# A change to a kernel

A Trainium2 kernel in raw Bass. Each change is traced through the code before it is run; then its result is given, and at the end why.

## The inputs

From the reference program:

~~~python
D_MODEL = 1024
BATCH = 1
SEQ = 512
DEPTH = 2
D_CONV = D_MODEL
CONV_WIDTH = 3
RET_HEADS = 4
RET_QK_DIM = 128
RET_V_DIM = 256
RET_QK = RET_HEADS * RET_QK_DIM
RET_V = RET_HEADS * RET_V_DIM
CHUNK = 128
ROPE_BASE = 10000.0
D_FF = 4 * D_MODEL
EPS = 1e-6
MAX_START = 1024
IN_SIZES = (D_CONV, D_CONV, D_CONV, RET_QK, RET_QK, RET_V, RET_V, D_MODEL, D_MODEL)
D_IN = 3 * D_CONV + 2 * RET_QK + 2 * RET_V + 2 * D_MODEL
DEPTH_2 = 1
MEM_LEN = 256
NSA_HEADS = 8
NSA_KV_HEADS = 2
NSA_HEAD_DIM = 64
NSA_REP = NSA_HEADS // NSA_KV_HEADS
CMP_BLOCK = 32
CMP_STRIDE = 16
SEL_BLOCK = 64
N_SELECT = 16
WINDOW = 512
Q_BLOCK = 128
NSA_WIDTH = NSA_HEADS * NSA_HEAD_DIM
KV_WIDTH = NSA_KV_HEADS * NSA_HEAD_DIM
GMLP_WIDTH = 256
GMLP_GROUPS = 4
GMLP_CHUNK = 128
CONV_WIDTH_2 = 256
CONV_TAPS = 31
MIX_WIDTH = NSA_WIDTH + GMLP_WIDTH + CONV_WIDTH_2
IN_WIDTH = sum(IN_SPLITS)
XATTN_HEADS = 4
XATTN_HEAD_DIM = D_MODEL // XATTN_HEADS
D_FF_2 = 2816
FFN_CONV_TAPS = 3
NEG_INF = -1e30
def setup_inputs(seed=0):
    out = dict(first_inputs(seed))
    for name, value in second_inputs(seed + 1).items():
        if name != "x":
            out[name + "_2"] = value
    return out
def setup_inputs(seed=0):
    import zlib
    import numpy as np
    out = dict(_drawn_inputs(seed))
    spreads = {}
    factors = {'ret_norm': 6.43,
     'mix_norm_g_2': 3.499,
     'gmlp_ln_g_2': 8.0,
     'gmlp_ln_b_2': 8.0,
     'gmlp_bs_2': 8.0,
     'conv_dw_b_2': 3.565,
     'conv_ln_g_2': 6.051,
     'conv_ln_b_2': 7.83,
     'mix_out_g_2': 3.609,
     'xattn_norm_g_2': 8.0,
     'mem_norm_g_2': 8.0,
     'ffn_norm_g_2': 4.938,
     'ffn_dw_b_2': 4.994,
     'final_norm_g_2': 2.913}
    for name, (base, spread) in spreads.items():
        noise = np.random.default_rng([zlib.crc32(name.encode()), seed]).standard_normal(out[name].shape)
        drawn = base * np.exp(spread * noise) if base else spread * noise
        out[name] = __import__('jax').numpy.asarray(drawn.astype(out[name].dtype))
    for name, factor in factors.items():
        out[name] = (out[name] * factor).astype(out[name].dtype)
    return out
~~~

## The kernel

This version passes the check below. Parts that the changes do not touch are left out, as marked.

~~~python
from contextlib import ExitStack
import numpy as np
import concourse.bass as bass
from concourse import mybir
F32 = mybir.dt.float32
F32R = mybir.dt.float32r
I32 = mybir.dt.int32
BF16 = mybir.dt.bfloat16
ALU = mybir.AluOpType
ACT = mybir.ActivationFunctionType
AX = mybir.AxisListType.X
P = 128
T = 512
# ... lines 14 to 19 left out
EPS = 1e-6
# ... lines 21 to 37 left out
TAPS, FFN_TAPS = 31, 3
# ... lines 39 to 49 left out
Z_KW = Z_TOK + len(TOK_K)
Z_Q = Z_KW + 1
TOK0 = KV0 + 4 * P
Z_COLS = ([ZC0, ZC0 + 2 * P, ZC0 + P, ZC0 + 3 * P, KV0, KV0 + P, ZG0 + 2 * P, ZG0 + 3 * P, ZG0, ZG0 + P, KV0 + 2 * P]
          + [TOK0] * len(TOK_K) + [KV0 + 3 * P] + [i * P for i in range(4)])
NZ = len(Z_COLS)
MK = U2 + NZ
MV = MK + KB
OUT = MV + KB
XQ = OUT + KB
XO = XQ + KB
FFN = XO + KB
GROUPS = [(0, 8), (8, 8), (16, FB - 16)]
UPG = [FFN, FFN + 16, FFN + 40]
DNG = [FFN + 32, FFN + 52, FFN + 60]
U_END = FFN + 68
UP_UNITS = [(UPG[n] + 2 * i + side, b0 + i, side, n, i) for n, (b0, n_b) in enumerate(GROUPS) for i in range(n_b) for side in range(2)]
LAST_F = 4
LATE_BLOCKS = [(0, 2), (2, 4), (4, 6), (6, 8)]
LAST_PARTS = [(DNG[2] + LAST_F + n, LAST_F + n % LAST_F, n // LAST_F) for n in range(2 * (KB - LAST_F))]
ITS = [(c, rp) for c in reversed(range(NC)) for rp in range(REP // 2)]
STEPS2 = [(it, b, c, rp) for it, (c, rp) in enumerate(ITS) for b in range(2)]
N_STEPS = len(STEPS2)
# ... lines 73 to 78 stand in the diff
PART_ORDER = [4, 5, 6, 7, 0, 1, 2, 3]
TINY = 1e-30
V1_GAINS2, V1_CONV = 0, 7 * KB
V1_RET = V1_CONV + 3 * LAYERS * KB
V1_FREQ = V1_RET + LAYERS * KB
V1_GAINS = V1_FREQ + 5
V1_END = V1_GAINS + 2 * LAYERS * KB
V2_FFN = 2 * (TAPS + 3)
V2_PE = V2_FFN + 2 * FB * (FFN_TAPS + 1)
V2_END = V2_PE + 2 * CMP_BLOCK
C1_LOADS, C2_LOADS = 4, 15
NEG = -1e30
GAMMA_P = [float(np.float32((1.0 - 2.0 ** (-5 - h)) ** P)) for h in range(HEADS)]
DECAY_END = HEADS * 2 * P + HEADS
def layer_stack_kernel(nc, d, out):
    ctx = ExitStack()
    with ctx:
        def sb(name, shape, dt=F32):
            return ctx.enter_context(nc.sbuf_tensor(name, shape, dt))
        def sem(name):
            return ctx.enter_context(nc.semaphore(name))
        x = sb("x", [P, KB * T])
        raw = [sb(f"raw{i}", [P, KB, P]) for i in range(2)]
        wh = [sb(f"wh{i}", [P, KB, P], F32R) for i in range(4)]
        wl = [sb(f"wl{i}", [P, KB, P], F32R) for i in range(4)]
        with nc.sbuf_tensor("a_f32", [P, 2 * KB * T], F32) as a_f32:
            af = a_f32
        ah, al = sb("ah", [P, KB * T], F32R), sb("al", [P, KB * T], F32R)
        with nc.sbuf_tensor("b_f32", [P, 2 * KB * T], F32) as b_f32:
            bf = b_f32
        bh, bl = sb("bh", [P, KB * T], F32R), sb("bl", [P, KB * T], F32R)
        with nc.sbuf_tensor("c_f32", [P, 2 * KB * T], F32) as c_f32:
            cf = c_f32
        ch, cl = sb("ch", [P, KB * T], F32R), sb("cl", [P, KB * T], F32R)
        d1, d2 = sb("d1", [P, KB * T]), sb("d2", [P, KB * T])
# ... lines 114 to 116 left out
        hp = [sb(f"hp{i}", [P, TAPS - 1 + T]) for i in range(2)]
        ln_rows = sb("ln_rows", [P, 2, DV])
        diag = sb("diag", [P, P])
        diag_b = diag[:].bitcast(BF16).rearrange("p (i k) -> p i k", i=2)
        tril = sb("tril", [P, P])
        cmp_add, cmp_keep = sb("cmp_add", [P, NC, N_CMP]), sb("cmp_keep", [P, NC, N_CMP])
        k_cmp = sb("k_cmp", [P, N_CMP])
        v_cmp = sb("v_cmp", [P, 2, P])
        cmp_hid = [sb(f"cmp_hid{i}", [P, N_CMP]) for i in range(2)]
        cmp_w2 = [sb(f"cmp_w2{i}", [P, HD]) for i in range(2)]
        gates = sb("gates", [P, NC, GATES])
        vectors2 = sb("vectors2", [P, V2_END])
        row = sb("row", [P, 8, REP])
        row_cmp = sb("row_cmp", [P, 2, NSA_HEADS * NC])
        gm_bias = sb("gm_bias", [P, 2, P])
        bn = sb("bn", [P, NC, 6])
        mv = sb("mv", [P, NC, 2])
        mem_ms = sb("mem_ms", [P, 2])
        rstd = sb("rstd", [P, T])
        tmp = [sb(f"tmp{i}", [P, T]) for i in range(2)]
        tmp2 = sb("tmp2", [P, T])
        ident = sb("ident", [P, P])
        mean_d = sb("mean_d", [P, P])
        mean_v = sb("mean_v", [P, P])
        vectors1 = sb("vectors1", [P, V1_END + 2 * KB])
        eps = sb("eps", [P, 2])
        rstd_tok = sb("rstd_tok", [P, NC])
        v_sum = sb("v_sum", [P, HEADS, NC])
# ... lines 145 to 191 left out
        part_r = [d1[:, i * T:(i + 1) * T] for i in range(3)]
        part_acc = [d1[:, (3 + i) * T:(4 + i) * T] for i in range(3)]
# ... lines 194 to 236 left out
        o_sq_hi, o_sq_lo = sem("o_sq_hi"), sem("o_sq_lo")
        o_sq, var_done, o_std, y_done = sem("o_sq"), sem("var_done"), sem("o_std"), sem("y_done")
        vec2_in, c1_in, c2_in, mem_in = sem("vec2_in"), sem("c1_in"), sem("c2_in"), sem("mem_in")
        win_done, att_v, z_act, gate_tok, gate_act = sem("win_done"), sem("att_v"), sem("z_act"), sem("gate_tok"), sem("gate_act")
        cmp_mm, cmp_gelu, cmp_out = sem("cmp_mm"), sem("cmp_gelu"), sem("cmp_out")
        gm_in, gm_factor, gm_normed, mem_rec = sem("gm_in"), sem("gm_factor"), sem("gm_normed"), sem("mem_rec")
        gm_tr, gm_var, gm_std, gm_ready, ws_ready, mix_mm, mixed = (sem("gm_tr"), sem("gm_var"), sem("gm_std"), sem("gm_ready"),
                                                             sem("ws_ready"), sem("mix_mm"), sem("mixed"))
        mem_sq, mem_rms, mem_scaled, mem_tr, mem_hi, mem_lo = (sem("mem_sq"), sem("mem_rms"), sem("mem_scaled"), sem("mem_tr"),
                                                               sem("mem_hi"), sem("mem_lo"))
        s_att, s_cmp, shift_att, shift_cmp = sem("s_att"), sem("s_cmp"), sem("shift_att"), sem("shift_cmp")
        exp_att, exp_cmp, p_ready, pc_ready = sem("exp_att"), sem("exp_cmp"), sem("p_ready"), sem("pc_ready")
        t_att, pt_ready, o_att, o_taken = sem("t_att"), sem("pt_ready"), sem("o_att"), sem("o_taken")
        cv_sum, cv_mean, cv_sqs, cv_var, cv_std, cv_n, cv_y = (sem(n) for n in ("cv_sum", "cv_mean", "cv_sqs", "cv_var", "cv_std", "cv_n", "cv_y"))
        part_src, part_sqd, part_sum, part_ms, part_std = (sem(n) for n in ("part_src", "part_sqd", "part_sum", "part_ms", "part_std"))
        src2 = sem("src2")
        mean_out = sem("mean_out")
        w_att, p_act = sem("w_att"), sem("p_act")
        v_hi, v_lo, xt_lo = sem("v_hi"), sem("v_lo"), sem("xt_lo")
        xs_mm, xs_shift, x_exp, xp_ready, xt_mm, xt_copy, xo_mm = (sem(n) for n in (
            "xs_mm", "xs_shift", "x_exp", "xp_ready", "xt_mm", "xt_copy", "xo_mm"))
        ffn_src, ffn_tap, ffn_pre, ffn_silu = sem("ffn_src"), sem("ffn_tap"), sem("ffn_pre"), sem("ffn_silu")
        gained, rstd_half, fin_x = sem("gained"), sem("rstd_half"), [sem(f"fin_x{i}") for i in range(2)]
# ... lines 260 to 265 stand in the diff
        def x_part(k0, k1, at):
            return x[:].rearrange("p (k t) -> p k t", k=KB)[:, k0:k1, at:at + P]
        def half_blk(t, k, half):
            return t[:, k * T + half * T // 2:k * T + (half + 1) * T // 2]
        def blk(t, f):
            return t[:, bass.ds(f * T, T)]
        def units(eng, n, body):
            with eng.Fori(0, n // 4) as i:
                for j in range(4):
                    body(i * 4 + j, j)
        @block.sync
        def _(sp):
            w_in = d["w_in"].rearrange("l (k p) f -> p (l k) f", p=P)
            w_sq = {n: d[n].rearrange("l (k p) f -> p (l k) f", p=P) for n in ("w_conv_out", "w_ret_out", "w_o", "w_up", "w_down")}
            x_src = d["x"].rearrange("(k p) t -> p k t", p=P)
            x_dst = x[:].rearrange("p (k t) -> p k t", k=KB)
            def load_x(i):
                sp.dma_start(x_dst[:, 2 * i:2 * i + 2], x_src[:, 2 * i:2 * i + 2]).then_inc(x_in[i], 16)
            for l in range(LAYERS):
                for f in range(KB):
                    if l or f > 1:
                        sp.wait_ge(w_lo, l * UNITS + VV + f + 1)
                    k, col = l * KB + f % 4 * 2, W_IN_COL[VV] + f // 4 * T
# ... lines 289 to 295 left out
                def load(first, src, k0, col, n=KB):
                    def body(f, j):
                        u = l * UNITS + first + f
                        sp.wait_ge(w_lo, u + 1)
                        sp.dma_start(raw[j % 2][:], src[:, bass.ds(k0, KB), bass.ds(f * P + col, P)]).then_inc(raw_in[j % 2], 16)
                    units(sp, n, body)
# ... lines 302 to 352 left out
            load_units(MK, KB, v2["wk_2"], 0)
# ... lines 354 to 356 left out
                sp.dma_start(four_k(raw[u % 2]), v2["wv_2"][:, k:k + 4, col:col + MEM]).then_inc(raw_in[u % 2], 16)
            for first, name in ((OUT, "w_out_2"), (XQ, "wq_2"), (XO, "wo_2")):
                load_units(first, KB, v2[name], 0)
            def load_pairs(u0, b0, n):
                with sp.Fori(0, n // 2) as i:
                    for j in range(4):
                        u = u0 + j
                        sp.wait_ge(w_lo, i * 4 + (u + 1))
                        sp.dma_start(raw[u % 2][:], v2["up_2"][:, :, bass.ds(i * (2 * P) + ((j % 2) * F2 + (b0 + j // 2) * P), P)]).then_inc(raw_in[u % 2], 16)
            def load_down(u0, b0, n):
                with sp.Fori(0, 2) as i:
                    for j in range(4):
                        u = u0 + j
                        sp.wait_ge(w_lo, i * 4 + (u + 1))
                        sp.dma_start(raw[u % 2][:, 0:n], v2["down_2"][:, b0:b0 + n, bass.ds(i * (4 * P) + j * P, P)]).then_inc(raw_in[u % 2], 16)
            load_pairs(UPG[0], *GROUPS[0])
            load_pairs(UPG[1], *GROUPS[1])
            load_down(DNG[0], *GROUPS[0])
            load_pairs(UPG[2], *GROUPS[2])
            load_down(DNG[1], *GROUPS[1])
            load_down(DNG[2], *GROUPS[2])
        @block.gpsimd
# ... lines 379 to 384 stand in the diff
            def body(u, j):
                pool.wait_ge(w_hi, u + 1)
# ... lines 387 to 393 stand in the diff
            pool.wait_ge(rstd_half, 1)
            for k in range(KB):
                early = half_blk(x, k, 0)
                pool.tensor_tensor(early, early, rstd[:, 0:T // 2], ALU.mult).then_inc(fin_x[0], 1)
            pool.wait_ge(gained, LAST_F + len(LAST_PARTS))
            pool.wait_ge(rstd_half, 2)
            for k0, k1 in LATE_BLOCKS:
                mid = x_part(k0, k1, T // 2)
                pool.tensor_tensor(mid, mid, rstd[:, T // 2:T // 2 + P].unsqueeze(1).broadcast_to([P, k1 - k0, P]), ALU.mult).then_inc(fin_mid, 1)
        @block.scalar
        def _(act):
            act.dma_start(vectors1[:, 0:V1_END], d["vectors1"]).then_inc(vec_in, 16)
            act.sem_inc(gate_done, 2)
            act.wait_ge(ones_set, 1)
            act.activation(mv[:, 0, 0:1], mean_d[:, 0:1], ACT.Copy).then_inc(table_in, 1)
            def split_w(u, j):
                act.wait_ge(raw_in[j % 2], 16 * 1 + (u - j % 2) * 8)
                act.activation(wh[j][:], raw[j % 2][:], ACT.Copy).then_inc(w_hi, 1)
            def split_norm(src, g, k):
                act.activation(blk(ah if g[0] == "a" else bh, k), src, ACT.Copy, scale=g[1]).then_inc(in_hi, 1)
                act.activation(sq, src, ACT.Square).then_inc(sq_done, 1)
            def first_split(k):
# ... lines 416 to 436 left out
            def sqrt_ms(n, dst=rstd[:], src=stat_ps, bias=eps[:, 0:1]):
                act.wait_ge(ssq_mm, n)
                act.activation(dst, src, ACT.Sqrt, bias=bias).then_inc(std_done, 1)
            for l in range(LAYERS):
# ... lines 441 to 448 left out
                def only_ahead(first, n=KB):
                    units(act, n, lambda f, j: ahead(first, f, j))
# ... lines 451 to 455 left out
                for f in range(KB):
# ... lines 457 to 459 left out
                    elif f == 3:
# ... lines 461 to 464 left out
                    elif f == 4:
# ... lines 466 to 473 left out
                units(act, KB, conv_units)
# ... lines 475 to 479 left out
                def hi_units(first, src0, dst, dst_from=None):
                    def body(f, j):
                        ahead(first, f, j)
                        act.wait_ge(in_src, l * LAYER_SRC + src0 + f + 1)
                        act.activation(blk(dst, f), tmp2[:], ACT.Copy).then_inc(in_hi, 1)
                    units(act, KB, body)
                hi_units(CB, 0, bh)
                for h in range(HEADS):
                    for f in (2 * h, 2 * h + 1):
                        ahead(G, f, f % 4)
                        if f % 2 == 0 and h:
                            act.wait_ge(var_done, l * HEADS + h)
                            act.activation(o_sum, stat_ps, ACT.Sqrt, bias=eps[:, 0:1]).then_inc(o_std, 1)
                        elif f % 2 and h + 1 < HEADS:
# ... lines 494 to 505 left out
                act.activation(o_sum, stat_ps, ACT.Sqrt, bias=eps[:, 0:1]).then_inc(o_std, 1)
# ... lines 507 to 511 left out
                units(act, KB, ga_units)
# ... lines 513 to 518 left out
                units(act, KB, gb_units)
                hi_units(RET, 8, ah)
                def norm_units(first, dst, gain):
                    def body(f, j):
                        ahead(first, f, j)
                        act.wait_ge(evac, u0 + first + f + 3)
                        split_norm(blk(x, f), (dst, gains[:, bass.ds(l * 2 + gain, 1), bass.ds(f, 1)].rearrange("p a b -> p (a b)")), f)
                    units(act, KB, body)
# ... lines 527 to 536 left out
            sqrt_ms(LAYERS * 2 + 1, src=aux[:, 2], bias=eps[:, 1:2])
            sqrt_ms(LAYERS * 2 + 2, dst=rstd_x)
            def ahead2(u):
                act.wait_ge(mm, u + 1)
                if u + 4 < U_END:
                    split_w(u + 4, u % 4)
            def loop_ahead(u0, n, body=None):
                with act.Fori(0, n // 4) as i:
                    for j in range(4):
# ... lines 546 to 550 left out
                        if body:
                            body(i * 4 + j, j)
# ... lines 553 to 557 left out
            act.activation(mem_ms[:], mem_ms[:], ACT.Sqrt, scale=1.0 / D, bias=eps[:, 0:1]).then_inc(mem_rms, 1)
# ... lines 559 to 600 left out
            act.activation(mv[:, :, 1], mv[:, :, 1], ACT.Sqrt, bias=eps[:, 0:1]).then_inc(gm_std, 1)
            for f in range(3):
                ahead2(U2 + Z_Q + f)
                if f == 0:
                    act.wait_ge(gm_factor, 1)
                    for c in range(NC):
                        act.activation(v_ln[:, c], v_ln[:, c], ACT.Identity, scale=mv[:, c, 1:2], bias=mv[:, c, 0:1]).then_inc(gm_normed, 1)
            def exp_head(k, h):
                it, b, c, rp = STEPS2[k]
                nk = (c + 1) * P
                act.wait_ge(shift_att, 2 * k + h // 2 + 1)
                act.activation(p_buf(k)[:, h, 0:nk], aux[:, h, 0:nk], ACT.Exp, bias=row[:, 4 * b, h:h + 1],
                               accum_out=row[:, 4 * b + 1, h:h + 1]).then_inc(exp_att, 1)
            def take_turn(k, n):
                j = TURNS.index((k, n))
                act.wait_ge(t_att, j + 1)
                it = STEPS2[k][0]
                dst, end = (tmp[it % 2], P) if n < 0 else (pt_att[KEY_TURNS.index((k, n)) % 4], T)
                act.activation(dst[:, 0:end], o_ps[j % 2][:, 0:end], ACT.Copy).then_inc(pt_ready, 1)
            def weigh(k):
                it, b, c, rp = STEPS2[k]
                act.wait_ge(w_att, k + 1)
                for h in range(2, REP):
                    p = p_buf(k)[:, h, 0:(c + 1) * P]
                    act.activation(p, p, ACT.Copy, scale=row[:, 4 * b + 3, h:h + 1]).then_inc(p_act, 1)
            act.activation(gates[:], gates[:], ACT.Tanh, scale=0.5).then_inc(gate_act, 1)
            for h in range(REP):
                exp_head(0, h)
            ahead2(U2 + Z_Q + 3)
            act.wait_ge(mixed, 2)
# ... lines 631 to 647 stand in the diff
                    act.activation(mem_k[:, k * MEM:(k + 1) * MEM], unit_ps[0][:, (k % 2) * MEM:(k % 2 + 1) * MEM], ACT.Copy).then_inc(evac, 1)
                elif k % 2:
                    act.wait_ge(mm, MK + k + 1)
                    col = (k - KB) // 2 * MEM
                    for m in range(2):
                        act.activation(mem_v[:, m, col:col + MEM], unit_ps[0][:, m * MEM:(m + 1) * MEM], ACT.Copy).then_inc(evac, 1)
            def part_hi(n):
                act.wait_ge(src2, n + 1)
                act.activation(blk(ah, PART_ORDER[n]), part_x[n % 2], ACT.Copy).then_inc(in_hi, 1)
            def turns_of(k):
                return [turn for turn in TURNS if turn[0] == k]
            def nsa_squares(tokens):
                for f in range(4):
                    act.activation(part_sq[f][:, tokens], y_nsa[f][:, tokens], ACT.Square).then_inc(part_sqd, 1)
            def nsa_root(tokens, n):
                act.wait_ge(part_ms, n)
                act.activation(part_r[0][:, tokens], aux[:, 3, tokens], ACT.Sqrt, scale=D / (NSA_HEADS * HD), bias=eps[:, 0:1]).then_inc(part_std, 1)
            for k in range(N_STEPS):
                more = k + 1 < N_STEPS
                turns = turns_of(k - 1)
                for n in range(REP):
                    if n < len(turns):
# ... lines 670 to 672 left out
                    if n == 1:
                        if not more:
                            act.activation(mem_ms[:, 0:1], eps[:, 0:1], ACT.Sqrt)
# ... lines 676 to 679 left out
                ahead2(MK + k)
# ... lines 681 to 698 left out
            def norm_units2(first, gain, dst, squares):
                def body(f, j):
                    act.wait_ge(evac, f + (first + 3))
                    act.activation(blk(dst, f), blk(x, f), ACT.Copy, scale=gains2[:, gain, bass.ds(f, 1)]).then_inc(in_hi, 1)
                    act.activation(squares[j % 2], blk(x, f), ACT.Square).then_inc(sq_done, 1)
                loop_ahead(first, KB, body)
# ... lines 705 to 708 left out
            def x_exps(h):
                act.wait_ge(xs_shift, h + 1)
                s_x = aux[:, 2 * (h % 2):2 * (h % 2) + 2].rearrange("p b (c m) -> p (b c) m", m=MEM)
                for c in range(NC):
                    act.activation(x_p[:, c], s_x[:, c], ACT.Exp, scale=DV ** -0.5,
                                   bias=row[:, 0, c:c + 1], accum_out=row[:, 1, c:c + 1]).then_inc(x_exp, 1)
# ... lines 715 to 724 left out
            for f in range(KB):
# ... lines 726 to 729 left out
                elif f >= 2:
# ... lines 731 to 747 left out
            def up_units(first, end):
                for n in range(2 * first, 2 * end):
# ... lines 750 to 753 left out
                    act.activation(ffn_t[n % 4], tmp[n % 2][:], ACT.Identity, scale=ffn_taps[:, FFN_TAPS - 1, b:b + 1],
                                   bias=ffn_taps[:, FFN_TAPS, b:b + 1]).then_inc(ffn_tap, 1)
                    if side:
                        ffn_silu_of(pair)
                    elif pair > first:
# ... lines 759 to 769 left out
            act.activation(mem_ms[:, 0:1], eps[:, 0:1], ACT.Sqrt)
# ... lines 771 to 785 left out
        def _(dve):
# ... lines 787 to 818 left out
            done(dve.reciprocal(rstd[:], rstd[:]))
# ... lines 820 to 835 left out
            with dve.Fori(0, LAYERS) as l:
# ... lines 837 to 845 left out
                def loop(n, per, body):
                    with dve.Fori(0, n // 4) as i:
                        for j in range(4):
# ... lines 849 to 854 left out
                            body(i * 4 + j, j, step_done, step_wait)
# ... lines 856 to 859 left out
                def norm_factor(n):
                    dve.wait_ge(std_done, n)
                    done_l(dve.reciprocal(rstd[:], rstd[:]))
# ... lines 863 to 867 left out
                done_l(dve.tensor_tensor(by_tok, rstd[:].rearrange("p (c t) -> p c t", c=NC), ident[:].unsqueeze(1).broadcast_to([P, NC, P]), ALU.mult))
# ... lines 869 to 874 left out
                def centre(h):
# ... lines 876 to 879 left out
                    dve.tensor_tensor(head, head, v_sum[:, h].unsqueeze(2).broadcast_to([P, NC, DV]), ALU.add).then_inc(v_centred, 1)
# ... lines 881 to 912 left out
                def decay_scores(h):
                    dve.wait_ge(s_done, l * HEADS + h + 1)
                    dve.tensor_tensor(p_dec[h % 2].rearrange("p (c t) -> p c t", c=NC), aux[:, 0].rearrange("p (c t) -> p c t", c=NC),
                                      decay[:, 2 * h * P:(2 * h + 1) * P].unsqueeze(1).broadcast_to([P, NC, P]), ALU.mult).then_inc(p_done, 1)
                def states(h):
                    dve.wait_ge(kv_mm, l * HEADS + h + 1)
                    done_l(dve.tensor_copy(state(h, 1), aux[:, 2, 0:DV]))
                    done_l(dve.tensor_tensor(q_late(h), q_late(h), decay[:, (2 * h + 1) * P:(2 * h + 2) * P].unsqueeze(1).broadcast_to([P, NC - 1, P]), ALU.mult))
# ... lines 921 to 947 left out
                def head_factor(h):
                    dve.wait_ge(o_std, l * HEADS + h + 1)
                    done_l(dve.reciprocal(o_sum, o_sum))
# ... lines 951 to 982 left out
                def gate_units(first, n):
                    def body(f, j, step_done, step_wait):
                        unit_done(first, f)
                        dve.wait_ge(gate_done, l * 24 + n + f + 1)
                        dve.tensor_tensor(tmp[j % 2][:], unit_ps[j % 2][:], rstd[:], ALU.mult).then_inc(evac, 1)
                        if first == GB:
                            dve.wait_ge(in_hi, l * LAYER_SPLITS + KB + 8 + f + 1)
                            dve.tensor_tensor(blk(bl, f), blk(d2, f), blk(bh, f).bitcast(F32), ALU.subtract).then_inc(in_lo, 1)
                    return body
                ga_unit = gate_units(GA, 8)
                for f in range(KB):
                    if f == 0:
                        head_factor(HEADS - 1)
                    elif f == 1:
# ... lines 997 to 1015 left out
                def norm_units(first, dst_h, dst_l, gain, n, sq0):
# ... lines 1017 to 1019 left out
                    def body(f, j, step_done, step_wait):
                        unit_done(first, f)
                        dve.tensor_tensor(blk(x, f), unit_ps[j % 2][:], blk(x, f), ALU.add).then_inc(evac, 1)
                        dve.wait_ge(in_hi, l * LAYER_SPLITS + KB + n + f + 1)
                        dve.scalar_tensor_tensor(out=blk(dst_l, f), in0=blk(x, f), scalar=gains[:, bass.ds(l * 2 + gain, 1), bass.ds(f, 1)].rearrange("p a b -> p (a b)"),
                                                 in1=blk(dst_h, f).bitcast(F32), op0=ALU.mult, op1=ALU.subtract).then_inc(in_lo, 1)
                        dve.wait_ge(sq_done, l * 16 + KB + sq0 + f + 1)
                        step_wait()
                        if gain == 2:
                            step_done(dve.scalar_tensor_tensor(out=acc2, in0=sq, scalar=gain_sq[:, bass.ds(f, 1)], in1=acc2, op0=ALU.mult, op1=ALU.add))
                        step_done(dve.tensor_tensor(acc, acc, sq, ALU.add))
                    loop(KB, 2 if gain == 2 else 1, body)
                    wait_l()
                    if gain == 2:
                        done_l(dve.scalar_tensor_tensor(out=acc2, in0=acc, scalar=EPS, in1=acc2, op0=ALU.mult, op1=ALU.add))
# ... lines 1035 to 1038 left out
                def up_units(first, dst_h, dst_l, n):
                    def body(f, j, step_done, step_wait):
                        unit_done(first, f)
                        dve.tensor_tensor(tmp[0][:], unit_ps[j % 2][:], rstd[:], ALU.mult).then_inc(evac, 1)
                        dve.wait_ge(evac, u0 + first + f + 3)
                        dve.wait_ge(in_lo, l * LAYER_SPLITS + KB + n + f)
                        dve.scalar_tensor_tensor(out=tmp2[:], in0=tmp[0][:], scalar=0.0, in1=tmp[0][:], op0=ALU.max, op1=ALU.mult).then_inc(in_src, 1)
                        split_lo(dst_h, dst_l, f, n)
                    loop(KB, 0, body)
                def down_units(first):
                    def body(f, j, step_done, step_wait):
                        unit_done(first, f)
                        dve.tensor_tensor(blk(x, f), unit_ps[j % 2][:], blk(x, f), ALU.add).then_inc(evac, 1)
                    loop(KB, 0, body)
# ... lines 1053 to 1067 left out
            def go():
                dve.wait_ge(*last[0])
            def did(ins, s=dve_step):
                count[id(s)] = count.get(id(s), 0) + 1
                ins.then_inc(s, 1)
                last[0] = (s, count[id(s)])
# ... lines 1074 to 1079 left out
            def factor(n):
                dve.wait_ge(std_done, n)
                go()
                did(dve.reciprocal(rstd[:], rstd[:]))
# ... lines 1084 to 1108 left out
            def windows(i):
# ... lines 1110 to 1112 left out
                did(dve.tensor_tensor(cmp_win[i], win_src, cmp_pe[i].unsqueeze(2).broadcast_to([P, CMP_BLOCK, N_CMP]), ALU.add), win_done)
# ... lines 1114 to 1124 left out
            did(dve.tensor_tensor(by_tok, rstd[:].rearrange("p (c t) -> p c t", c=NC), ident[:].unsqueeze(1).broadcast_to([P, NC, P]), ALU.mult))
# ... lines 1126 to 1149 left out
            did(dve.reciprocal(mem_ms[:], mem_ms[:]), mem_rec)
# ... lines 1151 to 1157 left out
            mult(ws, ws, tril[:].unsqueeze(1).broadcast_to([P, 4, P]), ws_ready)
# ... lines 1159 to 1176 left out
            mult(gates[:], aux[:, :, 2 * P:TOK_N], rstd_tok[:].unsqueeze(2).broadcast_to([P, NC, GATES]), gate_tok)
# ... lines 1178 to 1191 left out
            did(dve.reciprocal(mv[:, :, 1], mv[:, :, 1]))
# ... lines 1193 to 1197 left out
            mult(v_ln, v_ln, ln_rows[:, 0].unsqueeze(1).broadcast_to([P, NC, DV]))
            go()
            did(dve.tensor_tensor(v_ln, v_ln, ln_rows[:, 1].unsqueeze(1).broadcast_to([P, NC, DV]), ALU.add), gm_ready)
# ... lines 1201 to 1204 left out
            for i in range(2):
                go()
                biased = tmp[1][:].rearrange("p (c t) -> p c t", c=NC)
                did(dve.tensor_tensor(biased, o_ps[i].rearrange("p (c t) -> p c t", c=NC), gm_bias[:, i].unsqueeze(1).broadcast_to([P, NC, P]), ALU.add))
# ... lines 1209 to 1216 left out
            def weigh(k):
# ... lines 1218 to 1223 left out
                did(dve.reciprocal(row[:, 4 * b + 3], row[:, 4 * b + 1]))
# ... lines 1225 to 1230 left out
            def compressed_scores():
# ... lines 1232 to 1234 left out
                for g in range(2):
                    go()
                    scores = o_ps[g].rearrange("p (c r n) -> p c r n", c=NC, n=32)[:, :, :, 0:N_CMP]
                    did(dve.tensor_tensor(cmp_of[g], scores, cmp_add[:].unsqueeze(2).broadcast_to([P, NC, REP, N_CMP]), ALU.add))
# ... lines 1239 to 1241 left out
                did(dve.tensor_tensor(p_cmp, p_cmp, row_cmp[:, 0].unsqueeze(2).broadcast_to([P, NSA_HEADS * NC, N_CMP]), ALU.subtract), shift_cmp)
            def compressed_weights():
                dve.wait_ge(exp_cmp, 1)
                by_token = p_cmp.rearrange("p (c h) n -> p c h n", c=NC)
                mult(by_token, by_token, cmp_keep[:].unsqueeze(2).broadcast_to([P, NC, NSA_HEADS, N_CMP]))
                total = row_cmp[:, 1]
                go()
                did(dve.tensor_reduce(total, p_cmp, AX, ALU.add))
                go()
                did(dve.tensor_scalar(total, total, TINY, None, ALU.max))
                go()
                did(dve.reciprocal(total, total))
                by_head = total.rearrange("p (c h) -> p c h", c=NC)
                mult(by_head, by_head, gates[:, :, 0:NSA_HEADS])
                mult(p_cmp, p_cmp, total.unsqueeze(2).broadcast_to([P, NSA_HEADS * NC, N_CMP]), pc_ready)
            shift(0, 0)
            shift(0, 1)
            some_taps(1)
            z_query(3)
            dve.wait_ge(gate_act, 1)
            go()
            did(dve.tensor_scalar(gates[:], gates[:], 0.5, 0.5, ALU.mult, ALU.add))
            def sum_of(dst, a, b, s):
# ... lines 1265 to 1280 stand in the diff
                sum_of(part_acc[2], part_sq[0], part_sq[1], s)
            def mixer_norms(k):
                if k == 2:
                    dve.wait_ge(part_sqd, 2)
                    sum_of(part_acc[1], part_sq[0], part_sq[1], part_src)
                elif k == CV_STEP - 1:
                    some_taps(2 * TAPS)
                    sum_of(part_acc[2], cv_a[0], cv_a[1], cv_sum)
                elif k == CV_STEP:
                    for i in range(2):
                        go()
                        did(dve.tensor_tensor(y_cv[i], cv_a[i], part_r[2], ALU.subtract))
                    square_sum(cv_sqs)
# ... lines 1294 to 1319 stand in the diff
                dst = d2[:, 2 * rp * T:(2 * rp + 2) * T].rearrange("p (i t) -> p i t", i=2)[:, :, c * P:(c + 1) * P]
                copy(dst, unit_ps[1][:, 0:2 * P].rearrange("p (i t) -> p i t", i=2), o_taken)
            part_of = [0] * 4 + [1] * 2 + [2] * 2
            def part_norm(n):
                k = PART_ORDER[n]
                go()
                did(dve.scalar_tensor_tensor(out=part_x[n % 2], in0=d2[:, k * T:(k + 1) * T], scalar=gains2[:, 1, k:k + 1], in1=part_r[part_of[k]],
                                             op0=ALU.mult, op1=ALU.mult), src2)
            def part_lo(n):
                k = PART_ORDER[n]
                dve.wait_ge(in_hi, IL + n + 1)
                go()
                did(dve.tensor_tensor(blk(al, k), part_x[n % 2], blk(ah, k).bitcast(F32), ALU.subtract), in_lo)
            def nsa_sums(tokens, n):
                total = part_acc[0][:, tokens]
                for f in range(1, 4):
                    dve.wait_ge(part_sqd, n + f + 1)
                    sum_of(total, total if f > 1 else part_sq[0][:, tokens], part_sq[f][:, tokens], part_src if f == 3 else dve_step)
            def nsa_factor(tokens, n):
                dve.wait_ge(part_std, n)
                go()
                did(dve.reciprocal(part_r[0][:, tokens], part_r[0][:, tokens]))
            for k, (it, b, c, rp) in enumerate(STEPS2):
                if b == 1 and it:
                    take_out(it - 1)
                if k == 0:
                    weigh(k)
                if k + 1 < N_STEPS:
                    shift(k + 1, 0)
                    shift(k + 1, 1)
                read_mean(k)
                if k == 0:
                    compressed_scores()
                else:
                    weigh(k)
                if k == 1:
                    compressed_weights()
# ... lines 1357 to 1367 stand in the diff
                    part_lo(2)
                    part_lo(3)
                mixer_norms(k)
                for n in FIRST_NORMS.get(k, ()):
                    first_norm(n)
                if k == N_STEPS - 1:
                    nsa_sums(EARLY, 2)
            nsa_factor(slice(P, 5 * P // 2), 3)
            take_out(len(ITS) - 1)
            nsa_factor(slice(5 * P // 2, T), 3)
            nsa_sums(LATE, 6)
            nsa_factor(LATE, 4)
            part_norm(4)
            for n in range(5, KB):
                part_norm(n)
                part_lo(n - 1)
            part_lo(KB - 1)
            IL += KB
            SQ += KB
            def norm_product(first, gain, il, sq_n):
                go()
                did(dve.memset(acc, 0.0))
# ... lines 1390 to 1431 left out
            def x_softmax(h):
# ... lines 1433 to 1440 left out
                did(dve.reciprocal(row[:, 3], row[:, 1]))
                mult(x_p, x_p, row[:, 3].unsqueeze(2).broadcast_to([P, NC, MEM]), xp_ready)
# ... lines 1443 to 1453 left out
            for f in range(KB):
# ... lines 1455 to 1460 left out
                elif f % 2:
# ... lines 1462 to 1499 left out
            def up_units(first, end):
                for n in range(2 * first, 2 * end):
# ... lines 1502 to 1507 left out
                    elif pair > first:
                        up_taps(n - 1)
                        up_product(pair - 1)
            def down(group, pair):
                for f in range(KB):
# ... lines 1513 to 1518 left out
                    elif f == 1:
                        up_product(pair)
                    elif f == 2:
# ... lines 1522 to 1536 left out
            def invert(half):
                dve.wait_ge(std_done, LAYERS * 2 + 5 + half)
                go()
                if half:
                    did(dve.reciprocal(rstd[:, T // 2:T // 2 + P], aux[:, 2, T // 2:T // 2 + P]), rstd_half)
                    go()
                    did(dve.reciprocal(aux[:, 2, T // 2 + P:], aux[:, 2, T // 2 + P:]))
                else:
                    did(dve.reciprocal(rstd[:, 0:T // 2], rstd[:, 0:T // 2]), rstd_half)
# ... lines 1546 to 1560 left out
            def late(n):
                return aux[:, 2, T // 2 + P:].unsqueeze(1).broadcast_to([P, n, P])
# ... lines 1563 to 1565 left out
        def _(pe):
# ... lines 1567 to 1572 left out
            with pe.Fori(0, LAYERS) as l:
# ... lines 1574 to 1585 left out
                def product(first, x_hi, x_lo, splits=None, n=KB):
                    units(pe, n, lambda f, j: unit(first, f, j, x_hi, x_lo, splits if j == 0 else None))
# ... lines 1588 to 1592 left out
                def v_unit(f, inside=None):
# ... lines 1594 to 1599 left out
                    for at, (w, v, k, c) in enumerate(steps):
# ... lines 1601 to 1609 left out
                        elif w is wh:
                            if group == 0 and (f == 0 or c == 0):
                                pe.wait_ge(in_hi, l * LAYER_SPLITS + (k0 + k + 1))
                        elif k == 0 and c == 0:
# ... lines 1614 to 1793 left out
                    last.then_inc(mem_tr, 1)
            for f in range(Z_Q, Z_Q + 3):
                z(f)
            def mem_half(f, m):
                u = MK + f
                first = f < KB or f % 2 == 0
                if m == 0:
                    pe.wait_ge(w_lo, u + 3)
                    if first:
                        pe.wait_ge(evac, u + 2)
                for n in range(4):
                    if f < KB:
                        k = 4 * m + n
                        for q, (w, v) in enumerate(((wh, memh), (wh, meml), (wl, memh))):
                            last = pe.matmul(unit_ps[0][:, (f % 2) * MEM:(f % 2 + 1) * MEM], w[u % 4][:, k], v[:, k * MEM:(k + 1) * MEM],
                                             start=(k + q == 0), stop=(k == KB - 1 and q == 2))
                    else:
                        k = (0 if first else 4) + n
                        tokens = slice(k * MEM + m * P, k * MEM + (m + 1) * P)
                        for q, (v, w) in enumerate(((memh, wh), (meml, wh), (memh, wl))):
                            last = pe.matmul(unit_ps[0][:, m * MEM:(m + 1) * MEM], v[:, tokens], four_k(w[u % 4])[:, n],
                                             start=(first and m + n + q == 0), stop=(not first and m == 1 and n == 3 and q == 2))
# ... lines 1816 to 1822 stand in the diff
                    pe.wait_ge(ready, count)
                    pe.wait_ge(evac, MK + k + 2)
                    pe.matmul(unit_ps[0][:], mean_v[:], src, start=True, stop=True).then_inc(done, 1)
            means_read = {k: n + 1 for n, k in enumerate(sorted(MEANS))}
            def query(c, r, g):
                lanes = slice(g * HD, g * HD + HD)
                return lanes, q_t[r][lanes, c * P:(c + 1) * P]
            def att_scores(k, i):
                it, b, c, rp = STEPS2[k]
                for g in range(2):
                    lanes, q = query(c, 2 * rp + i, g)
                    pe.matmul(aux[:, 2 * i + g, 0:(c + 1) * P], q, k_att[b][lanes, 0:(c + 1) * P], start=True, stop=False)
                for g in range(2):
                    pe.matmul(aux[:, 2 * i + g, c * P:(c + 1) * P], diag_b[:, 0], diag_b[:, 1], start=False, stop=True).then_inc(s_att, 1)
            def compressed_scores(n):
                for m in range(n * NC * REP // 2, (n + 1) * NC * REP // 2):
                    for g in range(2):
                        lanes, q = query(m // REP, m % REP, g)
                        last = pe.matmul(o_ps[g][:, m * 32:m * 32 + N_CMP], q, k_cmp[lanes], start=True, stop=True)
                        if m == NC * REP - 1:
                            last.then_inc(s_cmp, 1)
            def turn_block(j):
# ... lines 1845 to 1859 left out
            def block_values(j):
# ... lines 1861 to 1866 left out
                else:
                    for g in range(2):
                        lanes, cols = slice(g * HD, g * HD + HD), slice(2 * g * P, (2 * g + 2) * P)
                        pe.matmul(unit_ps[1][lanes, 0:2 * P], v_att[b][:, n, lanes], pt_att[KEY_TURNS.index((k, n)) % 4][:, cols],
# ... lines 1871 to 1902 left out
            for k in range(N_STEPS):
# ... lines 1904 to 1915 left out
                if k in means_read:
                    pe.wait_ge(mean_out, means_read[k])
# ... lines 1918 to 1934 left out
            def nsa_mean(tokens, ready):
                pe.wait_ge(part_src, ready)
                pe.matmul(aux[:, 3, tokens], mean_d[:], part_acc[0][:, tokens], start=True, stop=True).then_inc(part_ms, 1)
# ... lines 1938 to 1948 left out
            pe.wait_ge(part_std, 3)
# ... lines 1950 to 1993 left out
            for f in range(KB):
# ... lines 1995 to 1997 left out
                elif f % 2:
# ... lines 1999 to 2074 left out
def shape_constants():
# ... lines 2076 to 2080 left out
    dec = [part for g in log_gamma for part in (np.where(rel >= 0, np.exp(g * np.maximum(rel, 0)), 0.0) * P ** -0.5,
                                                np.broadcast_to(np.exp(g * (i + 1)) * P ** -0.5, (P, P)))]
# ... lines 2083 to 2140 left out
~~~

## The check

Each version is built for the chip and then run in the instruction-level simulator with its race detector on. The run must end, and the outputs must be finite and agree with the reference within bounds. A version can fail by a data race, a semaphore race, a deadlock, NaN or inf, wrong values, a read of memory that it has not written, or a refusal by the build. The simulator fills memory that was never written with NaN and refuses most reads of bytes that still belong to an earlier tile.

## Change 1, to the kernel above

~~~diff
--- before.py
+++ after.py
@@ -73,6 +73,7 @@
 TURNS = [(k, n) for k, (it, b, c, rp) in enumerate(STEPS2) for n in [*range(c + 1)] + [-1] * b]
 KEY_TURNS = [turn for turn in TURNS if turn[1] >= 0]
 GM_STEP, CV_STEP = 4, 5
+MEAN_STEPS, ROOT_STEPS = (GM_STEP, CV_STEP, CV_STEP + 1, CV_STEP + 6), (GM_STEP, CV_STEP + 1, CV_STEP + 6)
 TAPS_AT = [0, 0, 5, 6]
 GM_PARTS, CV_PARTS = 12, 13
 FIRST_NORMS = {8: (0, 1, 2, 3), 11: (4,), 12: (5,), 14: (6, 7)}
@@ -260,6 +261,7 @@
         fin_mid = sem("fin_mid")
         out_st = sem("out_st")
         dve_begun, pe_begun = sem("dve_begun"), sem("pe_begun")
+        root_arg, less_half = sem("root_arg"), sb("less_half", [P, 1])
         block = ctx.enter_context(nc.Block())
         def last_square(n):
             return half_blk(d2, max(1, n - 2 * LAST_F + 4), LAST_PARTS[n][2])
@@ -379,6 +381,7 @@
         def _(pool):
             pool.memset(eps[:, 0:1], EPS)
             pool.memset(eps[:, 1:2], EPS * EPS)
+            pool.memset(less_half[:], -0.5)
             pool.memset(mean_d[:], 1.0 / D)
             pool.memset(mean_v[:], 1.0 / DV).then_inc(ones_set, 1)
             pool.sem_inc(w_lo, 2)
@@ -387,7 +390,19 @@
                 for half in (slice(0, KB // 2), slice(KB // 2, KB)):
                     last = pool.tensor_tensor(wl[j][:, half], raw[j % 2][:, half], wh[j][:, half].bitcast(F32), ALU.subtract)
                 last.then_inc(w_lo, 1)
-            units(pool, U_END // 4 * 4, body)
+            def inverse_root(n, t, s):
+                pool.wait_ge(mean_out, MEAN_STEPS.index(n) + 1)
+                pool.tensor_scalar(t, t, EPS, None, ALU.add).then_inc(root_arg, 1)
+                pool.wait_ge(root_arg, ROOT_STEPS.index(n) + 1)
+                pool.tensor_tensor(t, t, less_half[:].broadcast_to([P, T]), ALU.pow).then_inc(s, 1)
+            ROOTS = {GM_STEP: (part_r[1], part_std), CV_STEP + 1: (part_r[2], cv_std), CV_STEP + 6: (part_r[2], part_std)}
+            alone = MK // 4 * 4
+            units(pool, alone, body)
+            for u in range(alone, alone + 20):
+                body(u, u % 4)
+                if u - MK - 4 in ROOTS:
+                    inverse_root(u - MK - 4, *ROOTS[u - MK - 4])
+            units(pool, U_END // 4 * 4 - alone - 20, lambda u, j: body(u + (alone + 20), j))
             for u in range(U_END // 4 * 4, U_END):
                 body(u, u % 4)
             pool.wait_ge(gained, KB)
@@ -631,17 +646,10 @@
             for i in range(2):
                 act.activation(part_sq[i], y_gm[i], ACT.Square).then_inc(part_sqd, 1)
             def mixer_norms(k):
-                if k == CV_STEP + 1:
-                    act.wait_ge(mean_out, 3)
-                    act.activation(part_r[2], part_r[2], ACT.Sqrt, bias=eps[:, 0:1]).then_inc(cv_std, 1)
-                    act.activation(part_r[1], part_r[1], ACT.Sqrt, bias=eps[:, 0:1]).then_inc(part_std, 1)
-                elif k == CV_STEP + 3:
+                if k == CV_STEP + 4:
                     act.wait_ge(cv_n, 1)
                     for i in range(2):
                         act.activation(part_sq[i], y_cv[i], ACT.Tanh).then_inc(cv_y, 1)
-                elif k == CV_STEP + 5:
-                    act.wait_ge(mean_out, 4)
-                    act.activation(part_r[2], part_r[2], ACT.Sqrt, bias=eps[:, 0:1]).then_inc(part_std, 1)
             def mem_copy(k):
                 if k < KB:
                     act.wait_ge(mm, MK + k + 1)
@@ -1265,16 +1273,12 @@
                 go()
                 did(dve.tensor_tensor(dst, a, b, ALU.add), s)
             MEANS = {GM_STEP: (part_ms, 1, part_r[1]), CV_STEP: (cv_mean, 1, part_r[2]), CV_STEP + 1: (cv_var, 1, part_r[2]),
-                     CV_STEP + 5: (part_ms, 2, part_r[2])}
+                     CV_STEP + 6: (part_ms, 2, part_r[2])}
             def read_mean(k):
                 if k in MEANS:
                     ready, n, dst = MEANS[k]
                     dve.wait_ge(ready, n)
                     copy(dst, unit_ps[0][:], mean_out)
-            def root_inverse(n, t):
-                dve.wait_ge(part_std, n)
-                go()
-                did(dve.reciprocal(t, t))
             def square_sum(s):
                 for i in range(2):
                     mult(part_sq[i], y_cv[i], y_cv[i])
@@ -1294,26 +1298,20 @@
                 elif k == CV_STEP + 1:
                     go()
                     did(dve.reciprocal(rstd_x, rstd_x))
-                elif k == CV_STEP + 2:
+                elif k == CV_STEP + 3:
                     dve.wait_ge(cv_std, 1)
-                    go()
-                    did(dve.reciprocal(part_r[2], part_r[2]))
                     for i in range(2):
                         mult(y_cv[i], y_cv[i], part_r[2])
                     for i in range(2):
                         go()
                         did(dve.tensor_scalar(y_cv[i], y_cv[i], conv_taps[:, TAPS + 1, i:i + 1], conv_taps[:, TAPS + 2, i:i + 1], ALU.mult, ALU.add),
                             cv_n if i else dve_step)
-                elif k == CV_STEP + 4:
+                elif k == CV_STEP + 5:
                     for i in range(2):
                         dve.wait_ge(cv_y, i + 1)
                         go()
                         did(dve.scalar_tensor_tensor(out=y_cv[i], in0=part_sq[i], scalar=1.0, in1=y_cv[i], op0=ALU.add, op1=ALU.mult))
                     square_sum(part_src)
-                elif k == CV_STEP + 5:
-                    root_inverse(1, part_r[1])
-                elif k == CV_STEP + 6:
-                    root_inverse(2, part_r[2])
             def take_out(it):
                 c, rp = ITS[it]
                 dve.wait_ge(o_att, 2 * (it + 1))
@@ -1357,11 +1355,13 @@
                 if k < len(TAPS_AT):
                     some_taps(TAPS_AT[k])
                 if k == GM_PARTS:
+                    dve.wait_ge(part_std, 1)
                     part_norm(0)
                     part_norm(1)
                 elif k == CV_PARTS:
                     part_lo(0)
                     part_lo(1)
+                    dve.wait_ge(part_std, 2)
                     part_norm(2)
                     part_norm(3)
                 elif k == CV_PARTS + 1:
@@ -1816,7 +1816,7 @@
                 if m:
                     last.then_inc(mm, 1)
             MEANS = {GM_STEP: (part_src, 1, part_acc[1], part_ms), CV_STEP: (cv_sum, 1, part_acc[2], cv_mean),
-                     CV_STEP + 1: (cv_sqs, 1, part_acc[2], cv_var), CV_STEP + 5: (part_src, 2, part_acc[2], part_ms)}
+                     CV_STEP + 1: (cv_sqs, 1, part_acc[2], cv_var), CV_STEP + 6: (part_src, 2, part_acc[2], part_ms)}
             def mixer_mean(k):
                 if k in MEANS:
                     ready, count, src, done = MEANS[k]
~~~

### Trace

1. Hunks in order.
 - Constants: `MEAN_STEPS` = (4, 5, 6, 11), `ROOT_STEPS` = (4, 6, 11).
 - New semaphore `root_arg` and new `less_half` [P,1].
 - Pool: memset of `less_half`.
 - Pool loop cut in three, with `inverse_root` on `part_r[1]` and `part_r[2]`, raising `root_arg`, `part_std` and `cv_std`.
 - ACT `mixer_norms`: three Sqrts go; the Tanh moves from step 8 to 9.
 - DVE `MEANS`: last entry moves from 10 to 11; `root_inverse` goes.
 - DVE `mixer_norms`: normalise moves 7→8 and gating 9→10; the reciprocals go.
 - DVE part norms: waits on `part_std` 1 and 2.
 - PE `MEANS`: last entry moves from 10 to 11, using `unit_ps[0]` and `evac`.

2. `less_half` and `eps`. The memset of `less_half` stands on Pool before the first `w_lo` work, and its only reader is Pool, after hundreds of units. Each Q7 core serves its own 16 partitions in both instructions, so the write and the read of a partition are on one core. The immediate `EPS` needs no buffer. The operands are SBUF fp32, so the rule that GpSimd cannot touch PSUM is kept: `part_r` is a slice of `d1`. Whether `ALU.pow` in a Pool `tensor_tensor` is accepted is something the Trainium skill does not say; nothing printed refuses it. Growth is 4 bytes per partition.

3. Pool loop coverage. `alone = MK // 4 * 4` lies in MK-3..MK. The unrolled range ends at `alone + 19`, which is at least MK+16. The roots come after units MK+8, MK+10 and MK+15, all inside it. The remaining count `U_END // 4 * 4 - alone - 20` is a multiple of 4, so `units` covers it exactly, and u = alone+20+i keeps j = u % 4. No unit is skipped or doubled.

4. Does a root hold up the weights its own input needs? The root for n = 4 stands after unit MK+8 and waits `mean_out` 1, produced at DVE step 4. PE's `mem_half` for unit MK+4 needs `w_lo` MK+7, which with the initial 2 means unit MK+4 is done. That is already past. The same spacing of four units holds for n = 6 and n = 11, so the root itself makes no cycle.

5. Semaphore counts. `mean_out`: the waits are 1, 3 and 4 for steps 4, 6 and 11, matching DVE copies at 4, 5, 6, 11. `root_arg` waits are 1, 2, 3, each following its own increment. `part_std` now has Pool for 1 and 2 and ACT for 3 and 4. ACT's `nsa_root` first waits `part_ms`; PE raises that after `part_src` from `nsa_sums(EARLY, 2)` at DVE step 15, and DVE has passed `part_std` 2 at step 13. So the Pool increments are ordered before ACT's.

6. `part_r[2]` reuse. DVE copies the mean at step 5, reads it in the subtraction, and overwrites it at step 6 with `go()` behind. Pool updates it after `mean_out` 3. The multiplies at step 8 wait `cv_std` 1. The copy at step 11 follows those on DVE and Pool has finished its earlier write. `part_r[1]` is written at step 4, and read at step 12 after `part_std` 1. The removed ACT `mean_out` waits guarded only the removed Sqrts among the printed lines.

7. Tanh and gating. `cv_n` is raised at DVE step 8, ACT uses it at its step 9, and DVE waits `cv_y` at 10. `square_sum(part_src)` at 10 makes `part_src` 2, so the PE mean, which needs `part_src` 2, can be no earlier than 11 unless DVE order changes. That source is available before DVE reaches step 11.

8. Does the mean at step 11 have `unit_ps[0]` free? `mixer_mean(k)` does `pe.wait_ge(evac, MK + k + 2)` and then writes all 512 columns of `unit_ps[0]` with `start=True`. The counts of `evac` are needed. `mem_half` for a first unit waits `evac` u+2 = MK+f+2, meaning every unit before f was evacuated; the count before unit 0 is thus MK+2. `mem_copy` adds 1 for each k < 8. For k ≥ 8 only odd k copies, adding 2.
 - k = 4: the wait is MK+6, which is units 0..3. Met.
 - k = 5, 6: MK+7 and MK+8. Met likewise.
 - Old k = 10: MK+12 = units 0..7 (8) plus the pair 8, 9 (2) plus MK+2. Met, and the bank is empty.
 - New k = 11: MK+13. After pair 8, 9 the count is MK+12. The next increments come from `mem_copy(11)`.

9. What does `mem_copy(11)` need? `act.wait_ge(mm, MK + k + 1)` = `mm` MK+12, raised by the `if m:` branch of `mem_half(11, 1)`. Units 10 and 11 form one accumulation: `first` is true for 10 and false for 11, and unit 11 stops it at m = 1, n = 3. So unit 10 leaves a partial sum in `unit_ps[0]` with no evacuation before unit 11.

10. Where on PE does `mixer_mean(11)` stand relative to unit 11? The call itself is in left-out lines, so the order is worked out from what must hold for steps 4 to 6. At k = 4 the wait MK+6 does not cover unit 4's evacuation, while the mean overwrites the whole bank, including unit 4's columns `(f % 2) * MEM`. Were the mean after unit 4, that result could be lost before ACT copied it. The step's printed `if k in means_read: pe.wait_ge(mean_out, means_read[k])` also fits holding the unit's matmuls back until DVE has read the mean. So the mean precedes unit k's matmuls.

11. The cycle then: PE stands at `evac` ≥ MK+13 before unit 11; `evac` stays at MK+12 until ACT's `mem_copy(11)`; ACT waits `mm` MK+12; only PE's unit 11 raises it. DVE waits `part_ms` 2 in `read_mean(11)`, and Pool waits `mean_out` 4 after unit MK+15. Could another increment fill `evac`? The printed NSA evacuation of `unit_ps[1]` goes to `o_taken`, and the old count of exactly MK+12 for `first` units leaves no room for others.

12. If the placement were instead after unit 11, the wait MK+13 would pass after the first of the two copies of `mem_v`, and the mean would overwrite a bank ACT still reads. Step 11 is therefore bad either way, but the order that steps 4 to 6 require gives the hang.

13. Weighing. Roots, semaphore counts and loop cuts close. The move of the mean from even step 10 to odd step 11 puts it inside the accumulation pair 10/11, where its `evac` count cannot be reached. This happens on every schedule and no data race is met before it. The forecast is a deadlock among PE, ACT, DVE and Pool at step 11.

Verdict before the run: it deadlocks (chance of passing: 6 in 100).

### Result

The version deadlocked.

~~~text
DeadlockException: Deadlock detected!
simulate(): machine quiescent with 27 timeline(s) still parked — deadlock:
  core 0 I-15419: parked on SemWait { wait: SyncWait { sync_type: semaphore, id: 105, ant_name: Some("evac"), wait_mode: sem_ge_imm, wait_value: Some(336), wait_reg: None }, receive_overhead_ns: 29 }
  core 0 I-17649: parked on SemWait { wait: SyncWait { sync_type: semaphore, id: 103, ant_name: Some("w_lo"), wait_mode: sem_ge_reg, wait_value: None, wait_reg: Some("SP_tmp_1932") }, receive_overhead_ns: 0 }
  core 0 I-2394: parked on SemWait { wait: SyncWait { sync_type: semaphore, id: 102, ant_name: Some("w_hi"), wait_mode: sem_ge_imm, wait_value: Some(339), wait_reg: None }, receive_overhead_ns: 35 }
  core 0 I-5604: parked on SemWait { wait: SyncWait { sync_type: semaphore, id: 183, ant_name: Some("t_att"), wait_mode: sem_ge_imm, wait_value: Some(38), wait_reg: None }, receive_overhead_ns: 8 }
[cut]
~~~

## Trying a fix

Steps 8 to 11 of the trace found this fault. `evac` 336 is MK+13 with MK = 323, PE's wait before the mean; `w_hi` 339 is Pool at unit MK+15; `t_att` 38 holds ACT in step 11, before `mem_copy(11)`. The mean needs an even step; step 10 precedes its source.

~~~diff
--- before.py
+++ after.py
@@ -74,5 +74,5 @@
 KEY_TURNS = [turn for turn in TURNS if turn[1] >= 0]
 GM_STEP, CV_STEP = 4, 5
-MEAN_STEPS, ROOT_STEPS = (GM_STEP, CV_STEP, CV_STEP + 1, CV_STEP + 6), (GM_STEP, CV_STEP + 1, CV_STEP + 6)
+MEAN_STEPS, ROOT_STEPS = (GM_STEP, CV_STEP, CV_STEP + 1, CV_STEP + 7), (GM_STEP, CV_STEP + 1, CV_STEP + 7)
 TAPS_AT = [0, 0, 5, 6]
 GM_PARTS, CV_PARTS = 12, 13
@@ -396,5 +396,5 @@
                 pool.wait_ge(root_arg, ROOT_STEPS.index(n) + 1)
                 pool.tensor_tensor(t, t, less_half[:].broadcast_to([P, T]), ALU.pow).then_inc(s, 1)
-            ROOTS = {GM_STEP: (part_r[1], part_std), CV_STEP + 1: (part_r[2], cv_std), CV_STEP + 6: (part_r[2], part_std)}
+            ROOTS = {GM_STEP: (part_r[1], part_std), CV_STEP + 1: (part_r[2], cv_std), CV_STEP + 7: (part_r[2], part_std)}
             alone = MK // 4 * 4
             units(pool, alone, body)
@@ -1274,5 +1274,5 @@
                 did(dve.tensor_tensor(dst, a, b, ALU.add), s)
             MEANS = {GM_STEP: (part_ms, 1, part_r[1]), CV_STEP: (cv_mean, 1, part_r[2]), CV_STEP + 1: (cv_var, 1, part_r[2]),
-                     CV_STEP + 6: (part_ms, 2, part_r[2])}
+                     CV_STEP + 7: (part_ms, 2, part_r[2])}
             def read_mean(k):
                 if k in MEANS:
@@ -1817,5 +1817,5 @@
                     last.then_inc(mm, 1)
             MEANS = {GM_STEP: (part_src, 1, part_acc[1], part_ms), CV_STEP: (cv_sum, 1, part_acc[2], cv_mean),
-                     CV_STEP + 1: (cv_sqs, 1, part_acc[2], cv_var), CV_STEP + 6: (part_src, 2, part_acc[2], part_ms)}
+                     CV_STEP + 1: (cv_sqs, 1, part_acc[2], cv_var), CV_STEP + 7: (part_src, 2, part_acc[2], part_ms)}
             def mixer_mean(k):
                 if k in MEANS:
~~~

At step 12 the mean waits `evac` MK+14, which the two copies of `mem_copy(11)` complete, so no accumulation is open. The root follows unit MK+16 = 339, the last of the unrolled range 320 to 339. DVE needs it at step 13; that unit's split needs only `mm` MK+13 from PE's step 12, after `mean_out` 4. The thinner gap, resting on left-out lines of PE and ACT, is the main risk. No count or space total grows. Chance of passing: 85 in 100.

The patched version passed the check.

The run confirms that a mean at step 12 passes; it was not run on a chip. The patch cures the fault, adding no wait. It gives up one step between the last root and `part_norm(2)`. Preparing the input a step earlier for a mean at step 10 is another place. "needs only `mm` MK+13" is false: `split_w` also waits `raw_in[j % 2]`.

## Why change 1 failed

The code decides this case: the mean overwrites all of `unit_ps[0]`, so its `evac` wait must be one that copies made before the mean can fill. From unit 8 on, `elif k % 2` copies only after the odd unit, so the bank is free only between pairs. Before the change the last mean stood at step 10, where the wait was met with the pair 8, 9 copied and the next pair not begun. A chip would hang too, since the same counts hold on every schedule (not run).

The trace in hindsight. The forecast was right, and steps 8 to 11 decided it. Step 11 misplaces two waiters. "ACT waits `mm` MK+12" is not where ACT stands: it is parked earlier, on `t_att`. "Pool waits `mean_out` 4 after unit MK+15" is also wrong: Pool is parked on `w_hi`, before finishing unit MK+15. The cycle holds all the same. Step 10 rested on left-out lines for the place of the mean. The `t_att` park shows that PE had not reached the turns ACT needs in step 11; it does not by itself show that the mean stands before unit 11, which rests on step 10's argument. Whether Pool accepts `ALU.pow`, open in step 2, is settled for the build and simulator by the patched version, which keeps it.

To carry over. When a use of a shared PSUM bank moves to another step of a software pipeline, recount its semaphore wait at the new step. Check also that the step does not fall inside an accumulation pair whose only evacuation comes after the second half.
